# A change to a kernel

A Trainium2 kernel in raw Bass. Each change is traced through the code before it is run; then its result is given, and at the end why.

## The inputs

From the reference program:

~~~python
D_MODEL = 1024
BATCH = 1
SEQ = 256
DEPTH = 2
DN_ALPHA = (2.0 * DEPTH) ** 0.25
DN_BETA = (8.0 * DEPTH) ** -0.25
LN_EPS = 1e-5
RWKV_WIDTH = D_MODEL // 2
RWKV_HEAD = 64
RWKV_HEADS = RWKV_WIDTH // RWKV_HEAD
RWKV_W_RANK = 64
RWKV_A_RANK = 64
RWKV_G_RANK = 128
RWKV_GN_EPS = 1e-5 * RWKV_HEAD
RWKV_COLS = 3 * RWKV_WIDTH + RWKV_W_RANK + RWKV_A_RANK + RWKV_G_RANK
MLSTM_WIDTH = D_MODEL // 2
MLSTM_HEAD = 128
MLSTM_HEADS = MLSTM_WIDTH // MLSTM_HEAD
MLSTM_CONV = 4
MLSTM_CHUNK = 64
MLSTM_COLS = 4 * MLSTM_WIDTH + 2 * MLSTM_HEADS
FOX_HEAD = 64
FOX_HEADS = D_MODEL // FOX_HEAD
FOX_WIDTH = FOX_HEADS * FOX_HEAD
FOX_QBLOCK = 128
FOX_COLS = 4 * FOX_WIDTH + FOX_HEADS
PEER_HEADS = 8
PEER_NKEYS = 128
PEER_EXPERTS = PEER_NKEYS * PEER_NKEYS
PEER_TOPK = 16
PEER_DKEY = 256
PEER_DHALF = PEER_DKEY // 2
PEER_TOKBLOCK = 128
kernel_name = 'hybrid_rwkv7_mlstm_fox_peer'
~~~

The reference program's inputs, by name, type and shape:

~~~text
x: float32 [1, 256, 1024]
l0_w_in: float32 [1024, 3848]
l0_rwkv_mu: float32 [1792]
l0_rwkv_w0: float32 [512]
l0_rwkv_w_up: float32 [64, 512]
l0_rwkv_a0: float32 [512]
l0_rwkv_a_up: float32 [64, 512]
l0_rwkv_g_up: float32 [128, 512]
l0_rwkv_k_k: float32 [512]
l0_rwkv_k_a: float32 [512]
l0_rwkv_r_k: float32 [8, 64]
l0_rwkv_ln_g: float32 [8, 64]
l0_rwkv_ln_b: float32 [8, 64]
l0_mlstm_conv_w: float32 [4, 1024]
l0_mlstm_conv_b: float32 [1024]
l0_mlstm_ig_b: float32 [4]
l0_mlstm_fg_b: float32 [4]
l0_mlstm_hn_g: float32 [4, 128]
l0_mlstm_hn_b: float32 [4, 128]
l0_w_out: float32 [1024, 1024]
l0_ln1_g: float32 [1024]
l0_ln1_b: float32 [1024]
l0_peer_wq: float32 [1024, 2048]
l0_peer_k1: float32 [8, 128, 128]
l0_peer_k2: float32 [8, 128, 128]
l0_peer_u: float32 [16384, 1024]
l0_peer_v: float32 [16384, 1024]
l0_ln2_g: float32 [1024]
l0_ln2_b: float32 [1024]
l1_w_in: float32 [1024, 4112]
l1_fox_qn_g: float32 [16, 64]
l1_fox_kn_g: float32 [16, 64]
l1_fox_f_b: float32 [16]
l1_w_out: float32 [1024, 1024]
l1_ln1_g: float32 [1024]
l1_ln1_b: float32 [1024]
l1_peer_wq: float32 [1024, 2048]
l1_peer_k1: float32 [8, 128, 128]
l1_peer_k2: float32 [8, 128, 128]
l1_peer_u: float32 [16384, 1024]
l1_peer_v: float32 [16384, 1024]
l1_ln2_g: float32 [1024]
l1_ln2_b: float32 [1024]
~~~

## The kernel

This version passes the check below. Parts that the changes do not touch are left out, as marked.

~~~python
from contextlib import ExitStack
import concourse.bass as bass
from concourse import mybir
F32 = mybir.dt.float32
U32 = mybir.dt.uint32
ALU = mybir.AluOpType
ACT = mybir.ActivationFunctionType
AX_X = mybir.AxisListType.X
P = 128
D = 1024
SEQ = 256
NB = SEQ // P
KT = D // P
ALPHA = 4.0 ** 0.25
LN_EPS = 1e-5
RW = 512
RH, RN = 8, 64
RT = RW // P
CH = 64
NCH = SEQ // CH
RWKV_COLS = 3 * RW + 64 + 64 + 128
MW = 512
MH, MN = 4, 128
LEVELS = [2, 4, 8, 16, 32]
FH, FN = 16, 64
STEPS = FH // 2
EH = 8
NK = 128
TOPK = 16
SLOTS = EH * TOPK
GROUPS = 4
PAIRS = tuple((2 * g, 2 * g + 2) for g in range(GROUPS))
FIRST_PAIR, LATER = PAIRS[:1], PAIRS[1:]
FIRST_GROUPS = ((0, 1), (1, 2)) + PAIRS[1:]
RING = 10
DIAGS = 8
HEADS_FIRST = 3
NPAIRS = SLOTS // 2
PE_LAG, ROW_LAG = 1, 2
def first_pairs(g, hook):
    return 0 if g == 0 else int(hook in (2, 5)) if g == 1 else 1
def later_pairs(g, hook):
    return 1
def tail_pairs(hook):
    return int(hook in (0, 1, 2, 4, 5, 6))
def routed_pairs(g, hook):
    return int((8 * g + hook) % 3 != 2)
def pairs_before_exp(g):
    return sum(routed_pairs(j, i) for j in range(g + 1) for i in range(8 if j < g else 6))
NEW_PAIRS, EARLY_PAIRS = 2, 2
RMS_PAIRS = 2
OUT_PAIRS, NORM_PAIRS = 1, 3
QUERY_PAIRS = 1
def strip_pairs(i):
    return 1
def attention_pairs(s):
    return 2 if s < STEPS else 0
def on_vector(n, s):
    return False
def row_orders():
    pe, dve = {}, {}
    for n in range(2 * NB):
        for s in range(SLOTS):
            rows = dve if on_vector(n, s) else pe
            rows[(n, s)] = len(rows)
    return pe, dve
PE_ROW, DVE_ROW = row_orders()
def rows_before(rows, n):
    return sum(1 for m, _ in rows if m < n)
def gates_before(n, h):
    groups = FIRST_GROUPS if n == 0 else PAIRS
    earlier = len(FIRST_GROUPS) + (n - 1) * GROUPS if n else 0
    return earlier + next(i for i, (h0, h1) in enumerate(groups) if h0 <= h < h1) + 1
STRIP = 256
WRING = 3
BIG = 3.0e38
def unit_heads():
    return [(b, 2 * q + odd) for b in range(NB) for odd in range(2) for q in range(RH // 2)]
UNITS = unit_heads()
UNIT = {bh: u for u, bh in enumerate(UNITS)}
def parameter_rows():
    rows, at = {}, 0
    for name, n in (("mu", RWKV_COLS // P), ("w0", RT), ("a0", RT), ("k_k", RT), ("k_a", RT), ("r_k", RT),
                    ("ln_g", RT), ("ln_b", RT), ("conv_w", 4 * 8), ("conv_b", 8), ("hn_g", MH), ("hn_b", MH),
                    ("qn_g", 8), ("kn_g", 8)):
        rows[name] = (at, n)
        at += n
    return rows, at
def attention_plan(b):
    order = []
    for s in range(STEPS + 2):
        if s < STEPS:
            order += [("att", FH * b + 2 * s), ("att", FH * b + 2 * s + 1)]
        if 1 <= s < STEPS + 1:
            order.append(("att_turn", STEPS * b + s - 1))
        if s >= 2 and (s - 2) % 4 == 3:
            order.append(("att_out", 2 * b + (s - 2) // 4))
    return order
NORMS = [(0, 0), (0, 1), (1, 0), (2, 0), (1, 1), (2, 1), (3, 0), (3, 1)]
NORM_LOADS = [sum(NORMS[i][0] != NORMS[i - 1][0] for i in range(1, e + 1)) + 1 for e in range(len(NORMS))]
def bank_plan():
    plan = [("rwkv_in", 14), ("lora_w", 2), ("lora_a", 2), ("lora_g", 2), ("kk_norm", 2),
            ("conv_in", 8), ("bonus", 2), ("token_turn", 6), ("scores", 16), ("ab", 4), ("gates_in", 1), ("vo_in", 4)]
    for m in LEVELS:
        plan.append(("inv_t", 4))
        plan.append(("inv_d", 4))
    plan += [("mrow_turn", 1), ("mv_turn", 2), ("mx_row", 2), ("qk", 4)]
    for c in range(NCH):
        plan += [("y_turn", NB)] * (c == NCH - 1)
        plan += [("seq_x", 1), ("seq_u", 1)] + ([("seq_s", 1)] if c < NCH - 1 else []) + [("seq_y", 1)]
        if c < NB:
            plan.append(("hnum", 2))
    plan += [("y_turn", NB), ("mix_out", 4)]
    plan += [("x_turn", 2), ("peer_q", 1), ("x_turn", 2), ("peer_s", 1), ("peer_q", 2), ("peer_s", 1)]
    for h in range(1, EH):
# ... lines 116 to 118 left out
    for b in range(NB):
        plan += [("experts", 2), ("x_turn", 2), ("fox_f", 1), ("fox_qk", 4), ("fox_v", 2), ("fox_og", 2), ("fox_rms", 4)]
        plan += [(name, 1) for name, _ in attention_plan(b)]
        plan += [("o_turn", 2), ("mix_out", 2), ("x_turn", 2)] + [("peer_q", 1), ("peer_s", 1)] * GROUPS
    plan += [("experts", 2)]
    return plan
def build(nc, T, out):
    ROWS, NROWS = parameter_rows()
    ctx = ExitStack()
    with ctx:
        def sb(name, shape, dt=F32):
            return ctx.enter_context(nc.sbuf_tensor(name, shape, dt))
        sems = {}
        def S(name):
            if name not in sems:
                sems[name] = ctx.enter_context(nc.semaphore(name))
            return sems[name]
        psum = ctx.enter_context(nc.psum_tensor("psum", [P, 8, 512], F32))
# ... lines 137 to 160 left out
        def bank(name, k):
            return psum[:, bank_of[(name, k)], :]
        def claim(pe, name, k):
            if former[(name, k)]:
                before, i = former[(name, k)]
                pe.wait_ge(S(before + "_taken"), i + 1)
            return bank(name, k)
        def await_filled(eng, name, k):
            eng.wait_ge(S("banks_filled"), fills[(name, k)])
        def full(eng, name, k):
            await_filled(eng, name, k)
            return bank(name, k)
        ident = sb("ident", [P, P])
        pair_ones = sb("pair_ones", [P, P])
        ones = sb("ones", [P, SEQ])
        masks = sb("masks", [P, D])
        score_mask = masks[:, 0:2 * P].rearrange("p (g n) -> p g n", g=2)
        level_mask = masks[:, 2 * P:8 * P].rearrange("p (g n) -> p g n", g=6)
        acc = masks[:]
        early = sb("early", [P, 4 * P])
        causal_st, level_one = early[:, 0:3 * P], early[:, 3 * P:4 * P]
        causal_ts = sb("causal_ts", [P, SEQ + P])
        iota16 = sb("iota16", [P, TOPK])
        pars = sb("pars", [P, P])
        one_mu = sb("one_mu", [P, RWKV_COLS // P])
        kn8 = sb("kn8", [P, 8])
        small = pars[:, NROWS:NROWS + 4]
        cexp = sb("cexp", [P, 6])
        def par(name, i=0):
            at, n = ROWS[name]
            return pars[:, at + i:at + i + 1]
        xres = sb("xres", [P, NB, D])
        xT = sb("xT", [P, KT, SEQ])
        ln_par = sb("ln_par", [P, 2, D])
        lnst = sb("lnst", [P, NB, 12])
        lnmv = sb("lnmv", [P, NB, 2])
        lnrs = sb("lnrs", [P, NB])
        wring = sb("wring", [P, WRING, KT, STRIP])
        ARENA = 36352
        A = sb("arena", [P, ARENA])
        def cut(at, n):
            assert at + n <= ARENA, (at, n)
            return A[:, at:at + n]
        strips = []
        def add_strips(w, c0, c1, name, first, per):
            for i, c in enumerate(range(c0, c1, STRIP)):
                n = min(STRIP, c1 - c)
                laid = T[w][c // STRIP] if n == STRIP else T[w + "_rest"]
                strips.append((laid.rearrange("p (k n) -> p k n", k=KT),
                               n, name, first + (int(i * per) if per < 1 else (i + 1) * per - 1)))
        M0 = RWKV_COLS
        add_strips("l0_w_in", 0, M0, "rwkv_in", 0, 2)
        add_strips("l0_w_in", M0, M0 + 2 * MW, "conv_in", 0, 2)
        add_strips("l0_w_in", M0 + 4 * MW, M0 + 4 * MW + 2 * MH, "gates_in", 0, 1)
        add_strips("l0_w_in", M0 + 2 * MW, M0 + 4 * MW, "vo_in", 0, 1)
        add_strips("l0_w_out", 0, D, "mix_out", 0, 1)
        add_strips("l0_peer_wq", 0, 2048, "peer_q", 1, 1)
        for b in range(NB):
            strips.append((T["l1_w_in_rest"].rearrange("p (k n) -> p k n", k=KT), P, "fox_f", b))
            add_strips("l1_w_in", 0, 2 * D, "fox_qk", 4 * b, 0.5)
            add_strips("l1_w_in", 2 * D, 3 * D, "fox_v", 2 * b, 0.5)
            add_strips("l1_w_in", 3 * D, 4 * D, "fox_og", 2 * b, 0.5)
            add_strips("l1_w_out", 0, D, "mix_out", 4 + 2 * b, 0.5)
            add_strips("l1_peer_wq", 0, 2048, "peer_q", EH + 1 + 4 * b, 0.5)
        strip_at = [0]
        def next_strip(pe):
            n = strip_at[0]
            strip_at[0] += 1
            pe.wait_ge(S(f"strip_loaded{n % WRING}"), 16 * (n // WRING + 1))
            return wring[:, n % WRING]
        R = cut(0, 14 * SEQ)
        r_all, k_all, v_all = cut(0, 1024), cut(1024, 1024), cut(2048, 1024)
# ... lines 233 to 235 left out
        AR = cut(8704, 2048).rearrange("p (t b two n) -> p t b two n", t=RT, b=NB, two=2)
# ... lines 237 to 241 left out
        SC = cut(15872, 8192).rearrange("p (u f n) -> p u f n", u=16, f=4)
        a_all, logw, cumw, pinv, pprev, pfull, kk_all, tmp = (cut(24064 + 1024 * i, 1024) for i in range(8))
        DT, Tm, LM = (cut(26112 + 2048 * i, 2048).rearrange("p (u n) -> p u n", u=16) for i in range(3))
        DC = cut(24064, 2048).rearrange("p (two u n) -> p two u n", two=2, u=16)
# ... lines 246 to 251 left out
        h_tok = mq_all
        yT = cut(28160, 2048).rearrange("p (k n) -> p k n", k=KT)
        mr = sb("mrows", [P, 6, SEQ])
        pend = sb("pend", [P, RT, NCH])
        gcol = sb("gcol", [P, 4 * MH])
        stat = sb("stat", [P, 4, 16])
        dcol = sb("dcol", [P, 8])
        ring = cut(0, RING * 2 * D).rearrange("p (j n) -> p j n", j=RING)
        behind = lambda at, n: cut(RING * 2 * D + at, n)
        sc1 = behind(0, 2048).rearrange("p (i n) -> p i n", i=16)
        keyT = behind(2048, 2048).rearrange("p (i n) -> p i n", i=16)
# ... lines 263 to 288 left out
        SQ = behind(8192, 2048).rearrange("p (t n) -> p t n", t=16)
        lg = behind(8192, 2 * 512).rearrange("p (j q n) -> p j q n", j=2, q=2)
        probT = behind(9216, 2 * 512).rearrange("p (j q s n) -> p j q s n", j=2, q=2, s=2)
        oT = behind(12288, D).rearrange("p (t n) -> p t n", t=KT)
        fz, fl, fc = mr[:, 0, 0:P], mr[:, 0, P:SEQ], mr[:, 1, :]
        amin, asum, arec = mr[:, 3, 0:32], mr[:, 3, 32:64], mr[:, 3, 64:96]
        class Steps:
            def __init__(self, eng, name):
                self.eng, self.sem, self.n = eng, S(name), 0
            def then(self, ins):
                ins.then_inc(self.sem, 1)
                self.n += 1
            def settle(self):
                self.eng.wait_ge(self.sem, self.n)
# ... lines 303 to 305 left out
        def _(sp):
            used = [0]
            def load_strips(n):
                for _ in range(n):
                    i = used[0]
                    used[0] += 1
                    src, w, _, _ = strips[i]
                    if i >= WRING:
                        await_filled(sp, strips[i - WRING][2], strips[i - WRING][3])
                    sp.dma_start(wring[:, i % WRING, :, 0:w], src).then_inc(S(f"strip_loaded{i % WRING}"), 16)
            sp.dma_start(xT[:], T["x_t"]).then_inc(S("xT_loaded"), 16)
            load_strips(2)
# ... lines 318 to 323 left out
            def load_ln(e):
                name = ("l0_ln1", "l0_ln2", "l1_ln1", "l1_ln2")[NORMS[e][0]]
                if e:
                    sp.wait_ge(S("x_normed"), e)
                sp.dma_start(ln_par[:, 0, :], T[name + "_g"].partition_broadcast(P)).then_inc(S("ln_loaded"), 16)
                sp.dma_start(ln_par[:, 1, :], T[name + "_b"].partition_broadcast(P)).then_inc(S("ln_loaded"), 16)
            def load_keys(l):
                sp.dma_start(keyT, T[f"l{l}_peer_keys"]).then_inc(S("keys_loaded"), 16)
            load_ln(0)
            load_strips(16 + WRING - 3)
            await_filled(sp, "seq_y", NCH - 1)
            load_keys(0)
            load_strips(6 - WRING)
            load_ln(2)
            load_strips(6)
            load_strips(WRING)
            await_filled(sp, "peer_s", EH)
            load_keys(1)
            for b in range(NB):
                load_strips(17 - WRING * (b == 0))
                load_ln(3 + 2 * b)
                load_strips(4 + 8)
# ... lines 346 to 351 left out
        def _(pool):
# ... lines 353 to 364 left out
            st.then(pool.iota(iota16[:], pattern=[[1, TOPK]], base=0, channel_multiplier=0,
                              allow_small_or_imprecise_dtypes=True))
            st.settle()
            def keep(ap, pattern, base, mult, op=ALU.is_ge, fill=0.0):
                st.then(pool.affine_select(out=ap, in_=ap, compare_op=op, fill=fill, base=base, pattern=pattern,
                                           channel_multiplier=mult))
# ... lines 371 to 401 left out
            def gather(l, b):
                n = 2 * l + b
                for s in range(SLOTS):
# ... lines 405 to 407 left out
                    if g >= RING:
# ... lines 409 to 411 left out
                        else:
                            pool.wait_ge(S("half_sums1"), DVE_ROW[former_slot] + 1)
                    pool.indirect_dma_start(out=ring[:, g % RING, :], out_offset=None, in_=T[f"l{l}_peer_uv"],
                                            in_offset=bass.IndirectOffsetOnAxis(ap=eid[:, b, s:s + 1], axis=0)
                                            ).then_inc(S(f"row{g % RING}"), 16)
            for l in range(2):
                for b in range(NB):
                    gather(l, b)
        @block.tensor
        def _(pe):
            mm, tp = nc.tensor.matmul, nc.tensor.transpose
            filled, nth = [0], {}
            def done(ins, name):
                assert fills[(name, nth.get(name, 0))] == filled[0] + 1
                nth[name] = nth.get(name, 0) + 1
                filled[0] += 1
                ins.then_inc(S("banks_filled"), 1)
            def turn_x(first, b):
                for half in range(2):
                    ps = claim(pe, "x_turn", first + half).rearrange("p (k n) -> p k n", k=4)
                    for q in range(4):
                        c = (4 * half + q) * P
                        last = tp(ps[:, q, :], xres[:, b, c:c + P], ident[:])
                    done(last, "x_turn")
            def project(ps, w, c0, cols, tok=slice(0, SEQ)):
                for k in range(KT):
                    last = mm(ps, w[:, k, c0:c0 + cols], xT[:, k, tok], start=(k == 0), stop=(k == KT - 1))
                return last
            def mixer0():
                pe.wait_ge(S("xT_loaded"), 16)
                def two_tiles_a_strip(name, n):
                    for t in range(n):
                        if t % 2 == 0:
                            w = next_strip(pe)
                        done(project(claim(pe, name, t)[:, 0:SEQ], w, P * (t % 2), P), name)
                two_tiles_a_strip("rwkv_in", 14)
# ... lines 448 to 451 left out
                for name, lo, hi, up, low in (("lora_w", 0, 64, waup, xwa), ("lora_a", 64, 128, waup, xwa),
                                              ("lora_g", 0, 128, gup, xg)):
                    for half in range(2):
                        ps = claim(pe, name, half)
                        for q in range(2):
                            t = 2 * half + q
                            last = mm(ps[:, q * SEQ:(q + 1) * SEQ], up[lo:hi, t * P:(t + 1) * P], low[lo:hi, :],
                                      start=True, stop=True)
                        done(last, name)
                def head_sums(name, ready):
                    pe.wait_ge(S("head_products"), ready)
                    for half in range(2):
                        done(mm(claim(pe, name, half), pair_ones[:], tmp[:, half * 512:(half + 1) * 512],
                                start=True, stop=True), name)
                head_sums("kk_norm", 1)
                two_tiles_a_strip("conv_in", 8)
# ... lines 468 to 475 left out
                for u in range(16):
# ... lines 477 to 480 left out
                    c = t * SEQ + b * P
                    mm(ps[:, 0:256], beta_all[lo:lo + 64, c:c + P], ar, start=True, stop=True)
                    done(mm(ps[:, 256:512], kappa_all[lo:lo + 64, c:c + P], ar, start=True, stop=True), "scores")
                for g in range(4):
                    ps = claim(pe, "ab", g).rearrange("p (u n) -> p u n", u=4)
                    for q in range(4):
# ... lines 487 to 490 left out
                        last = mm(ps[:, q, :], AR[lo:lo + 64, t, b, 0, :], beta_all[lo:lo + 64, c:c + P],
                                  start=True, stop=True)
                    done(last, "ab")
                w = next_strip(pe)
                ps = claim(pe, "gates_in", 0)
                project(ps[0:MH, 0:SEQ], w, 0, MH)
                done(project(ps[0:MH, SEQ:2 * SEQ], w, MH, MH), "gates_in")
                for t in range(4):
                    w = next_strip(pe)
                    ps = claim(pe, "vo_in", t)
                    for q in range(2):
                        last = project(ps[:, q * SEQ:(q + 1) * SEQ], w, P * q, P)
                    done(last, "vo_in")
                for i, m in enumerate(LEVELS):
                    last_level = m == LEVELS[-1]
                    for g in range(4):
                        pe.wait_ge(S("merge_ready"), 4 * i + g + 1)
                        ps = claim(pe, "inv_t", 4 * i + g)[:, 0:4 * CH].rearrange("p (u n) -> p u n", u=4)
                        for q in range(4):
                            last = mm(ps[:, q, :], LM[:, 4 * g + q, :], DC[:, 0, 4 * g + q, :], start=True, stop=True)
                        done(last, "inv_t")
                    for g in range(4):
# ... lines 513 to 515 left out
                        for q in range(4):
                            u = 4 * g + q
                            if not last_level:
                                mm(ps[:, 0, q, :], DT[:, u, :], Tc[:, u, :], start=True, stop=True)
                            last = mm(ps[:, 1, q, :], Tm[:, u, :], DC[:, 1, u, :], start=True, stop=True)
                        done(last, "inv_d")
                pe.wait_ge(S("m_rows"), 1)
# ... lines 523 to 533 left out
                for i in range(2):
                    ps = claim(pe, "mx_row", i)
                    for q in range(2):
                        h = 2 * i + q
                        last = mm(ps[:, q * SEQ:(q + 1) * SEQ], ident[0:MH, h:h + 1].to_broadcast([MH, P]),
                                  mr[0:MH, 4, :], start=True, stop=True)
                    done(last, "mx_row")
                for h in range(MH):
                    ps = claim(pe, "qk", h)
                    q, k = mq_all[:, h * SEQ:(h + 1) * SEQ], mk_all[:, h * SEQ:(h + 1) * SEQ]
                    mm(ps[:, 0:SEQ], k[:, 0:P], q, start=True, stop=True)
                    done(mm(ps[:, SEQ:SEQ + P], k[:, P:SEQ], q[:, P:SEQ], start=True, stop=True), "qk")
                def values(b):
                    for i in range(2):
                        pe.wait_ge(S("qk_taken"), 2 * i + 2)
                        ps = claim(pe, "hnum", 2 * b + i).rearrange("p (q n) -> p q n", q=2)
                        for q in range(2):
                            h = 2 * i + q
                            for s in range(b + 1):
                                c = b * P if s == 0 else SEQ
                                last = mm(ps[:, q, 0:MN + 1], scT[:, h, c:c + P], vaug[:, s, h, 0:MN + 1],
                                          start=(s == 0), stop=(s == b))
                        done(last, "hnum")
                def turn_heads(k, src, b, sem, n):
                    pe.wait_ge(S(sem), n)
                    ps = claim(pe, "y_turn", k).rearrange("p (t n) -> p t n", t=RT)
                    for t in range(RT):
                        last = tp(ps[:, t, :], src[:, b * 512 + t * P:b * 512 + (t + 1) * P], ident[:])
                    done(last, "y_turn")
                pe.wait_ge(S("inv_d_taken"), 4 * len(LEVELS))
                for c in range(NCH):
# ... lines 565 to 575 left out
                    for h in range(RH):
                        last = mm(ps[rows, h * RN:(h + 1) * RN], DT[rows, UNIT[(b, h)], rows],
                                  seq_x[rows, h * RN:(h + 1) * RN], start=True, stop=True)
                    done(last, "seq_u")
                    pe.wait_ge(S("seq_u_taken"), c + 1)
                    if c < NCH - 1:
                        ps = claim(pe, "seq_s", c).rearrange("p (t n) -> p t n", n=RN)
                        for h in range(RH):
                            t, hp = h // 2, 64 * (h % 2)
                            cols = slice(h * RN, (h + 1) * RN)
                            mm(ps[hp:hp + 64, t, :], kappa_tok[rows, b, cols], v_tok[rows, b, cols], start=True, stop=False)
                            last = mm(ps[hp:hp + 64, t, :], beta_tok[rows, b, cols], seq_u[rows, cols], start=False, stop=True)
                        done(last, "seq_s")
                    ps = claim(pe, "seq_y", c)
                    chunk_rows(c, ps, 1, [(3, v_tok[:, b, :]), (1, seq_u)], "seq_y")
                    if c < NB:
                        values(c)
                def project_out(ps, w, ks, first, end):
                    for b in range(NB):
                        for k in ks:
                            last = mm(ps[:, b * STRIP:(b + 1) * STRIP], yT[:, k, b * P:(b + 1) * P], w[:, k, :],
                                      start=first and (b, k) == (0, ks[0]), stop=end and (b, k) == (NB - 1, ks[-1]),
                                      skip_group_check=True)
                    return last
                pe.wait_ge(S("h_mixed"), 1)
                begun = []
                for i in range(WRING):
                    if i == WRING - 1:
                        for b in range(NB):
                            turn_heads(2 + b, y_tok, b, "y_normed", 1 + b)
                    w = next_strip(pe)
                    ps = claim(pe, "mix_out", i)
                    project_out(ps, w, range(RT, KT), True, False)
                    begun.append((ps, w))
                pe.wait_ge(S("mixed"), 1)
                for ps, w in begun:
                    done(project_out(ps, w, range(0, RT), False, True), "mix_out")
                w = next_strip(pe)
                done(project_out(claim(pe, "mix_out", WRING), w, range(0, KT), True, True), "mix_out")
            def chunk_rows(c, ps, which, products, name):
                b, lo = c // 2, CH * (c % 2)
                rows = slice(lo, lo + CH)
                def on_state(h, start, stop):
                    hp = 64 * (h % 2)
                    return mm(ps[rows, h * RN:(h + 1) * RN], AR[hp:hp + 64, h // 2, b, which, rows],
                              states[(c - 1) % 2][hp:hp + 64, h // 2, :], start=start, stop=stop, skip_group_check=True)
                last_far = max(h for h in range(RH) if 64 * (h % 2) != lo)
                opened = False
                for h in range(RH):
                    near = c > 0 and 64 * (h % 2) == lo
                    if near:
                        on_state(h, not opened, False)
                        opened = True
                    for i, (f, rhs) in enumerate(products):
                        last = mm(ps[rows, h * RN:(h + 1) * RN], SC[rows, UNIT[(b, h)], f, rows],
                                  rhs[rows, h * RN:(h + 1) * RN], start=not opened,
                                  stop=(c == 0 and h == RH - 1 and i == len(products) - 1), skip_group_check=True)
                        opened = True
                if c:
                    last.then_inc(S("row_tile_done"), 1)
                    far_waits[0] += 1
                    pe.wait_ge(S("row_tile_done"), far_waits[0])
                    for h in range(RH):
                        if 64 * (h % 2) != lo:
                            last = on_state(h, False, h == last_far)
                done(last, name)
            far_waits = [0]
            def score_keys(ps, q0, js, queries):
                for i, j in enumerate(js):
                    last = mm(ps[:, q0 + i, :], queries(j), keyT[:, (j % 2) * EH + j // 2, :], start=True, stop=True)
                return last
            def peer_scores0(ex):
                def queries(k, w, tok):
                    ps = claim(pe, "peer_q", k)
                    n = tok.stop - tok.start
                    for q in range(2):
                        last = project(ps[:, q * n:(q + 1) * n], w, P * q, P, tok)
                    done(last, "peer_q")
                def scores(k, h, blocks):
                    ps = claim(pe, "peer_s", k).rearrange("p (q n) -> p q n", q=4)
                    for i, b in enumerate(blocks):
                        last = score_keys(ps, 2 * i, (2 * h, 2 * h + 1), lambda j: qT[:, j, b * P:(b + 1) * P])
                    done(last, "peer_s")
                w = next_strip(pe)
                for b in range(NB):
                    pe.wait_ge(S("x_normed"), 1 + b)
# ... lines 662 to 669 left out
                queries(1, w, slice(P, SEQ))
                queries(2, next_strip(pe), slice(0, SEQ))
                pe.wait_ge(S("peer_q_taken"), 2)
                scores(1, 0, [1])
                for h in range(1, EH):
                    if h < EH - 1:
                        queries(h + 2, next_strip(pe), slice(0, SEQ))
                    pe.wait_ge(S("peer_q_taken"), h + 2)
                    scores(h + 1, h, range(NB))
                    if h >= HEADS_FIRST - 1:
                        ex.pairs(2 if h <= HEADS_FIRST else 4)
            def feature_strips(name, k, b, between):
                ps = claim(pe, name, k)
                for i in range(2):
                    w = next_strip(pe)
                    for q in range(2):
                        c = (2 * i + q) * P
                        last = project(ps[:, c:c + P], w, P * q, P, slice(b * P, (b + 1) * P))
                    if i:
                        done(last, name)
                    between(i)
            def token_strips(name, k, lhs, between):
                ps = claim(pe, name, k)
                for i in range(2):
                    w = next_strip(pe)
                    for kt in range(KT):
                        last = mm(ps[:, i * STRIP:(i + 1) * STRIP], lhs(kt), w[:, kt, :], start=(kt == 0), stop=(kt == KT - 1))
                    if i:
                        done(last, name)
                    between(i)
            class Experts:
                def __init__(self, n):
                    self.n, self.done, self.begun, self.ps = n, 0, False, None
                def row(self, s):
                    n, g = self.n, SLOTS * self.n + s
                    k = PE_ROW[(n, s)]
                    if not self.begun:
                        self.ps = [claim(pe, "experts", 2 * n + c) for c in range(2)]
                    pe.wait_ge(S("diags_made"), k + 1)
                    pe.wait_ge(S(f"row{g % RING}"), 16 * (g // RING + 1))
                    for c in range(2):
                        last = mm(self.ps[c], diag[k % DIAGS], ring[:, g % RING, D + c * 512:D + (c + 1) * 512],
                                  start=not self.begun, stop=True, skip_group_check=True)
                    last.then_inc(S("pe_rows"), 1)
                    self.begun = True
                def pair(self, q):
                    for s in (2 * q, 2 * q + 1):
                        if (self.n, s) in PE_ROW:
                            self.row(s)
                def pairs(self, count):
                    for p in range(self.done, min(self.done + count, NPAIRS)):
                        if p >= PE_LAG:
                            self.pair(p - PE_LAG)
                    self.done = min(self.done + count, NPAIRS)
                def finish(self):
                    self.pairs(NPAIRS)
                    for p in range(NPAIRS - PE_LAG, NPAIRS):
                        self.pair(p)
            def mixer1(b, ex):
# ... lines 729 to 731 left out
                pe.wait_ge(S("x_turn_taken"), 6 + 4 * b)
                done(project(claim(pe, "fox_f", b)[:, 0:P], next_strip(pe), 0, P, tok), "fox_f")
                ex.pairs(EARLY_PAIRS - PE_LAG)
                for i in range(4):
# ... lines 736 to 740 left out
                for i in range(4):
                    pe.wait_ge(S("squares"), 4 * b + i + 1)
                    done(mm(claim(pe, "fox_rms", 4 * b + i), pair_ones[:], SQ[:, 4 * i:4 * i + 4, :].rearrange("p t n -> p (t n)"),
                            start=True, stop=True), "fox_rms")
                ex.pairs(RMS_PAIRS)
                pe.wait_ge(S("qk_normed"), 4 * (b + 1))
                pe.wait_ge(S("decay_rows"), b + 1)
                w = P * (b + 1)
                for s in range(STEPS + 2):
                    if s < STEPS:
                        ps = [claim(pe, "att", FH * b + 2 * s + q)[:, 0:w] for q in range(2)]
                        for q in range(2):
                            lo = 64 * q
                            mm(ps[q], qc[lo:lo + 64, s, :], kc[lo:lo + 64, s, 0:w], start=True, stop=False)
                        for q in range(2):
                            h, lo = 2 * s + q, 64 * q
                            done(mm(ps[q], ident[lo:lo + 64, lo + h:lo + h + 1].to_broadcast([64, P]),
                                    fc[lo:lo + 64, 0:w], start=False, stop=True), "att")
                    ex.pairs(attention_pairs(s))
                    if 1 <= s < STEPS + 1:
# ... lines 761 to 780 left out
            def mixer1_tail(b, ex):
# ... lines 782 to 789 left out
                for i in range(2):
                    token_strips("mix_out", 4 + 2 * b + i, lambda kt: oT[:, kt, :], lambda j: ex.pairs(OUT_PAIRS))
                ex.pairs(NORM_PAIRS)
                pe.wait_ge(S("x_normed"), 4 + 2 * b)
# ... lines 794 to 818 left out
        def _(act):
            st = Steps(act, "scalar_step")
            af = nc.scalar.activation
            def taken(ins, name):
                ins.then_inc(S(name + "_taken"), 1)
            def copy(out_, in_):
                return nc.scalar.copy(out_, in_)
            ZERO, ONE, EPS_LN, EPS_RWKV, EPS_FOX = (cexp[:, i:i + 1] for i in range(5))
            def root(ready, n, ap, bias, scale, sem):
                act.wait_ge(S(ready), n)
                af(ap, ap, ACT.Sqrt, bias=bias, scale=scale).then_inc(S(sem), 1)
            def ln_root(e):
                root("ln_var", e + 1, lnmv[:, NORMS[e][1], 1:2], EPS_LN, 1.0, "ln_std")
            def take_x(first, b):
                for half in range(2):
                    ps = full(act, "x_turn", first + half)
                    taken(copy(xT[:, 4 * half:4 * half + 4, b * P:(b + 1) * P], ps.rearrange("p (k n) -> p k n", k=4)),
                          "x_turn")
# ... lines 837 to 909 left out
                def turned(k, half, b):
                    g, bias = (("ln_g", "ln_b"), ("hn_g", "hn_b"))[half]
                    ps = full(act, "y_turn", k)
                    for t in range(RT):
                        last = af(yT[:, 4 * half + t, b * P:(b + 1) * P], ps[:, t * P:(t + 1) * P], ACT.Identity,
                                  bias=par(bias, t), scale=par(g, t))
                    taken(last, "y_turn")
# ... lines 917 to 932 left out
                def queries(k, h, tok):
                    n = tok.stop - tok.start
                    taken(copy(qT[:, 2 * h:2 * h + 2, tok], full(act, "peer_q", k)[:, 0:2 * n].rearrange("p (q n) -> p q n", q=2)),
                          "peer_q")
                def scores(k, h, b0, b1):
                    nb = b1 - b0
                    ps = full(act, "peer_s", k)[:, 0:2 * nb * P].rearrange("p (b q n) -> p b q n", b=nb, q=2)
                    taken(copy(sc[:, b0:b1, 2 * h:2 * h + 2, :], ps), "peer_s")
# ... lines 941 to 947 left out
                def head(h):
                    if h < EH - 1:
                        queries(h + 2, h + 1, slice(0, SEQ))
                    scores(h + 1, h, 0, NB)
# ... lines 952 to 968 left out
                def __init__(self, n):
                    self.n, self.b, self.done = n, n % NB, 0
# ... lines 971 to 988 left out
                def pairs(self, count):
                    for p in range(self.done, min(self.done + count, NPAIRS)):
                        self.pair(p)
                    self.done = min(self.done + count, NPAIRS)
                def finish(self):
                    self.pairs(NPAIRS)
            gates_begun = [0]
            def gates(n, groups, meanwhile):
                for g, (h0, h1) in enumerate(groups):
                    for i in range(6):
                        meanwhile(g, i)
                    gate_exp(n, h0, h1)
                    for i in range(6, 8):
                        meanwhile(g, i)
            def gate_exp(n, h0, h1):
                gates_begun[0] += 1
                act.wait_ge(S("gate_shifted"), gates_begun[0])
                x = gate[:, n % NB, TOPK * h0:TOPK * h1]
                af(x, x, ACT.Exp).then_inc(S("gate_exp"), 1)
# ... lines 1008 to 1011 left out
                def strip_step(i):
                    ex.pairs(strip_pairs(i))
                    for g, (h0, h1) in enumerate(held):
                        if pairs_before_exp(g) == i + 1:
                            gate_exp(2, h0, h1)
# ... lines 1017 to 1072 left out
                def take_queries(g):
                    ps = full(act, "peer_q", EH + 1 + 4 * b + g).rearrange("p (q n) -> p q n", q=4)
                    taken(copy(qT1[:, 4 * g:4 * g + 4, :], ps), "peer_q")
                def take_scores(g):
                    ps = full(act, "peer_s", EH + 1 + 4 * b + g).rearrange("p (q n) -> p q n", q=4)
                    taken(copy(sc1[:, 4 * g:4 * g + 4, :], ps), "peer_s")
                taking = iter([(take_queries, 1), (take_scores, 1), (take_queries, 2), (take_scores, 2), (take_queries, 3),
                               (take_scores, 3)])
                def meanwhile(g, i):
                    if tail_pairs(i):
                        ex.pairs(1)
                        take, g = next(taking)
                        take(g)
# ... lines 1086 to 1108 left out
        def _(dve):
            v = nc.vector
            st = Steps(dve, "vector_step")
            tt, ts, stt = v.tensor_tensor, v.tensor_scalar, v.scalar_tensor_tensor
            def go(ins):
                st.then(ins)
                st.settle()
            def taken(ins, name):
                ins.then_inc(S(name + "_taken"), 1)
            def half_stats(b, c):
                st.then(v.bn_stats(lnst[:, b, 6 * c:6 * c + 6], halves(b)[c]))
            def layer_norm(e, known=0):
                b = NORMS[e][1]
                parts = halves(b)
                dve.wait_ge(S("ln_loaded"), 32 * NORM_LOADS[e])
                for c in range(known, 2):
                    half_stats(b, c)
                st.settle()
                v.bn_aggr(lnmv[:, b, :], lnst[:, b, :]).then_inc(S("ln_var"), 1)
                x, mean, rstd = xres[:, b, :], lnmv[:, b, 0:1], lnrs[:, b:b + 1]
                dve.wait_ge(S("ln_var"), e + 1)
                go(stt(x, x, mean, ln_par[:, 0, :], ALU.subtract, ALU.mult))
                dve.wait_ge(S("ln_std"), e + 1)
                go(v.reciprocal(rstd, lnmv[:, b, 1:2]))
                stt(x, x, rstd, ln_par[:, 1, :], ALU.mult, ALU.add).then_inc(S("x_normed"), 1)
                dve.wait_ge(S("x_normed"), e + 1)
# ... lines 1135 to 1143 left out
                v.tensor_reduce(ss, q, AX_X, ALU.add).then_inc(S("head_var"), 1)
# ... lines 1145 to 1147 left out
            def log_sigmoid(z, t, o, ready, logged, n=1):
                stt(t, z, -1.0, z, ALU.mult, ALU.max).then_inc(S(ready), 1)
                dve.wait_ge(S(logged), n)
                go(stt(o, z, 0.0, t, ALU.min, ALU.subtract))
# ... lines 1152 to 1181 left out
            def mixer0():
# ... lines 1183 to 1269 left out
                def merge_operand(i, g):
                    us = slice(4 * g, 4 * g + 4)
                    tt(LM[:, us, :], SC[:, us, 0, :], wide(level_mask[:, i + 1, :]), ALU.mult).then_inc(S("merge_ready"), 1)
# ... lines 1273 to 1308 left out
                for c in range(NCH):
# ... lines 1310 to 1322 left out
                        mlstm_values(c)
                    if c == NB - 1:
                        dve.wait_ge(S("hnum_taken"), 4)
                        head_norm(h_tok, mk_all, 0, NB * MH, MN, 1, "h_normed")
                    if c == NB:
                        ym = cut(29184, 1024)
                        dve.wait_ge(S("y_turn_taken"), 2)
                        tt(ym, ym, mo_all, ALU.mult).then_inc(S("h_mixed"), 1)
                    if c >= NB:
                        n = c - NB
                        dve.wait_ge(S("seq_y_taken"), NB * (n + 1))
                        head_norm(y_tok[:, n * 512:(n + 1) * 512], y_scratch[:, n * 512:(n + 1) * 512], n * RH, RH, RN, 2 + n,
                                  "y_normed")
                for b in range(NB):
                    block_of = lambda x: x.rearrange("p (t n) -> p t n", t=RT)[:, :, b * P:(b + 1) * P]
                    yr = block_of(cut(28160, 1024))
                    dve.wait_ge(S("y_turn_taken"), 3 + b)
                    go(tt(yr, yr, block_of(bonus_all), ALU.add))
                    go(tt(yr, yr, block_of(g_all), ALU.mult))
                dve.sem_inc(S("mixed"), 1)
                for i in range(4):
                    ps = full(dve, "mix_out", i).rearrange("p (b n) -> p b n", b=NB)
                    x = xres[:, :, i * STRIP:(i + 1) * STRIP]
                    if i == 0:
                        dve.wait_ge(S("x_loaded"), 16)
                    taken(stt(x, x, ALPHA, ps, ALU.mult, ALU.add), "mix_out")
                    if i == 1:
                        dve.wait_ge(S("mix_out_taken"), 2)
                        for b in range(NB):
                            half_stats(b, 0)
                dve.wait_ge(S("mix_out_taken"), 4)
                for b in range(NB):
                    layer_norm(b, 1)
            y_scratch = cut(25088, 1024)
            def halves(b):
                return [xres[:, b, c * 512:(c + 1) * 512] for c in range(2)]
            def top16(src, scratch, vals, idx, n, between):
                for i in range(n):
                    st.then(v.max(vals[:, i, 0:8], src[:, i, :]))
                between()
                st.settle()
                for i in range(n):
                    st.then(v.max_index(idx[:, i, 0:8], vals[:, i, 0:8], src[:, i, :]))
                    st.then(v.match_replace(scratch[:, i, :], vals[:, i, 0:8], src[:, i, :], -BIG))
                between()
                st.settle()
                for i in range(n):
                    st.then(v.max(vals[:, i, 8:16], scratch[:, i, :]))
                between()
                st.settle()
                for i in range(n):
                    st.then(v.max_index(idx[:, i, 8:16], vals[:, i, 8:16], scratch[:, i, :]))
                st.settle()
            gates_done = [0]
            def route(l, b, groups, between):
                vv = v16.rearrange("p (h two) k -> p h two k", two=2)
                iv = i16.rearrange("p (h two) k -> p h two k", two=2)
                cv = cand.rearrange("p h (i j) -> p h i j", i=TOPK)
                scratch, cscratch = scr.rearrange("p (i n) -> p i n", i=4), scr.rearrange("p (h n) -> p h n", h=2)
                iota = iota16[:].unsqueeze(1).unsqueeze(1)
                down = lambda x: x.unsqueeze(3).to_broadcast([P, nh, TOPK, TOPK])
                across = lambda x: x.unsqueeze(2).to_broadcast([P, nh, TOPK, TOPK])
                for g, (h0, h1) in enumerate(groups):
                    nh = h1 - h0
                    hooks = iter(range(8))
                    meanwhile = lambda: between(g, next(hooks))
                    hs, js, slots = slice(0, nh), slice(2 * h0, 2 * h1), slice(TOPK * h0, TOPK * h1)
# ... lines 1390 to 1417 left out
            class Stream:
                def __init__(self, n):
                    self.n, self.b, self.done = n, n % NB, 0
                    self.added = rows_before(DVE_ROW, n)
                def dot(self, s):
                    g = SLOTS * self.n + s
                    dve.wait_ge(S(f"row{g % RING}"), 16 * (g // RING + 1))
                    u = ring[:, g % RING, 0:D]
                    v.tensor_tensor_reduce(out=u, in0=u, in1=xres[:, self.b, :], scale=1.0, scalar=0.0, op0=ALU.mult,
                                           op1=ALU.add, accum_out=hid[:, self.b, s:s + 1]).then_inc(S("dots_done"), 1)
                def spend(self, q):
                    for s in (2 * q, 2 * q + 1):
                        if (self.n, s) in DVE_ROW:
                            dve.wait_ge(S("weights"), SLOTS * self.n + s + 1)
                            self.add(s)
                def add(self, s):
                    k, g = DVE_ROW[(self.n, s)], SLOTS * self.n + s
                    w = ga[:, self.b, s:s + 1]
                    for c in range(2):
                        part = acc[:, c * 512:(c + 1) * 512]
                        row = ring[:, g % RING, D + c * 512:D + (c + 1) * 512]
                        if k == self.added:
                            ts(part, row, w, None, ALU.mult).then_inc(S(f"half_sums{c}"), 1)
                        else:
                            dve.wait_ge(S(f"half_sums{c}"), k)
                            stt(part, row, w, part, ALU.mult, ALU.add).then_inc(S(f"half_sums{c}"), 1)
                def pairs(self, count):
                    for p in range(self.done, min(self.done + count, NPAIRS)):
                        self.dot(2 * p)
                        self.dot(2 * p + 1)
                        if p >= ROW_LAG:
                            self.spend(p - ROW_LAG)
                    self.done = min(self.done + count, NPAIRS)
                def finish(self):
                    self.pairs(NPAIRS)
                    for p in range(NPAIRS - ROW_LAG, NPAIRS):
                        self.spend(p)
                def combine(self):
                    n = self.n
                    dve.wait_ge(S("pe_rows"), rows_before(PE_ROW, n + 1))
                    for c, x in enumerate(halves(self.b)):
                        taken(stt(x, x, ALPHA, bank("experts", 2 * n + c), ALU.mult, ALU.add), "experts")
                    dve.wait_ge(S("experts_taken"), 2 * n + 2)
                    if rows_before(DVE_ROW, n + 1) > self.added:
                        for c, x in enumerate(halves(self.b)):
                            dve.wait_ge(S(f"half_sums{c}"), rows_before(DVE_ROW, n + 1))
                            st.then(tt(x, x, acc[:, c * 512:(c + 1) * 512], ALU.add))
                        st.settle()
            def mixer1(b, ex):
                def decay_sizes():
                    dve.wait_ge(S("fox_f_taken"), b + 1)
                    stt(fl, fz, -1.0, fz, ALU.mult, ALU.max).then_inc(S("f_abs"), 1)
                def meanwhile(g, i):
                    ex.pairs(routed_pairs(g, i))
                    if (g, i) == (0, 4):
                        decay_sizes()
# ... lines 1474 to 1491 left out
                def mixed(half):
                    hs, cs = slice(16 * b + 8 * half, 16 * b + 8 * half + 8), slice(512 * half, 512 * half + 512)
                    o = ogs[:, cs].rearrange("p (h n) -> p h n", n=FN)
                    dve.wait_ge(S("exped"), 16 * b + 8 * half + 8)
                    go(v.reciprocal(arec[:, hs], asum[:, hs]))
                    dve.wait_ge(S("fox_og_taken"), 2 * b + half + 1)
                    go(tt(o, o, arec[:, hs].unsqueeze(2).to_broadcast([P, 8, FN]), ALU.mult))
                    taken(tt(o, full(dve, "att_out", 2 * b + half).rearrange("p (h n) -> p h n", n=FN), o, ALU.mult), "att_out")
# ... lines 1500 to 1511 left out
            def mixer1_tail(b, ex):
                for i in range(2):
                    ex.pairs(2 * OUT_PAIRS)
                    x = xres[:, b, i * 512:(i + 1) * 512]
                    taken(stt(x, x, ALPHA, full(dve, "mix_out", 4 + 2 * b + i), ALU.mult, ALU.add), "mix_out")
                    dve.wait_ge(S("mix_out_taken"), 5 + 2 * b + i)
                    half_stats(b, i)
                layer_norm(3 + 2 * b, 2)
                ex.pairs(NORM_PAIRS)
                ex.pairs(QUERY_PAIRS)
                route(1, b, FIRST_PAIR, lambda g, i: ex.pairs(tail_pairs(i)))
            mixer0()
            ex = Stream(0)
            def meanwhile(g, i):
                if g == 1 and i == 0:
                    ex.pairs(2)
                ex.pairs(first_pairs(g, i))
# ... lines 1529 to 1548 left out
def kernel(**inputs):
# ... lines 1550 to 1585 left out
    for name, value in laid.items():
        a = _np.ascontiguousarray(value)
        arrays[name] = a
        T[name] = nc.dram_tensor(name, a.shape, mybir.dt.from_np(a.dtype), kind="ExternalInput").ap()
    out = nc.dram_tensor("out", (1, SEQ, D), F32, kind="ExternalOutput").ap()
# ... lines 1591 to 1594 left out
~~~

## The check

Each version is built for the chip and then run in the instruction-level simulator with its race detector on. The run must end, and the outputs must be finite and agree with the reference within bounds. A version can fail by a data race, a semaphore race, a deadlock, NaN or inf, wrong values, a read of memory that it has not written, or a refusal by the build. The simulator fills memory that was never written with NaN and refuses most reads of bytes that still belong to an earlier tile.

## Change 1, to the kernel above

~~~diff
--- before.py
+++ after.py
@@ -32,7 +32,7 @@
 PAIRS = tuple((2 * g, 2 * g + 2) for g in range(GROUPS))
 FIRST_PAIR, LATER = PAIRS[:1], PAIRS[1:]
 FIRST_GROUPS = ((0, 1), (1, 2)) + PAIRS[1:]
-RING = 10
+RING = 11
 DIAGS = 8
 HEADS_FIRST = 3
 NPAIRS = SLOTS // 2
@@ -72,7 +72,7 @@
     earlier = len(FIRST_GROUPS) + (n - 1) * GROUPS if n else 0
     return earlier + next(i for i, (h0, h1) in enumerate(groups) if h0 <= h < h1) + 1
 STRIP = 256
-WRING = 3
+WRING = 2
 BIG = 3.0e38
 def unit_heads():
     return [(b, 2 * q + odd) for b in range(NB) for odd in range(2) for q in range(RH // 2)]
@@ -196,7 +196,7 @@
         lnmv = sb("lnmv", [P, NB, 2])
         lnrs = sb("lnrs", [P, NB])
         wring = sb("wring", [P, WRING, KT, STRIP])
-        ARENA = 36352
+        ARENA = 38400
         A = sb("arena", [P, ARENA])
         def cut(at, n):
             assert at + n <= ARENA, (at, n)
@@ -610,8 +610,9 @@
                 pe.wait_ge(S("mixed"), 1)
                 for ps, w in begun:
                     done(project_out(ps, w, range(0, RT), False, True), "mix_out")
-                w = next_strip(pe)
-                done(project_out(claim(pe, "mix_out", WRING), w, range(0, KT), True, True), "mix_out")
+                for i in range(WRING, 4):
+                    w = next_strip(pe)
+                    done(project_out(claim(pe, "mix_out", i), w, range(0, KT), True, True), "mix_out")
             def chunk_rows(c, ps, which, products, name):
                 b, lo = c // 2, CH * (c % 2)
                 rows = slice(lo, lo + CH)
~~~

### Trace

1. Hunks in order.
 - `RING = 11` alters the ring slots, the semaphores `row{g % RING}`, and every `behind(at, n)` address, since that is `cut(RING * 2 * D + at, n)`.
 - `WRING = 2` alters the `wring` shape, the semaphores `strip_loaded{i % WRING}`, the counts in `load_strips` and the `begun` loop.
 - `ARENA = 38400` alters the arena's size and the bound in `cut`.
 - The last hunk turns one closing `mix_out` projection into a loop over `range(WRING, 4)`.

2. Space. A `wring` slot is 8 * 256 * 4 = 8192 bytes per partition, and one goes. The arena gains 2048 * 4 = 8192 bytes. The sum is unchanged. One `row` semaphore comes and one `strip_loaded` semaphore goes, so that count is unchanged too.

3. Do the strip counts still match? Layer 0 has 7 + 4 + 1 + 4 + 4 + 8 = 28 strips and each block of layer 1 has 1 + 8 + 4 + 4 + 4 + 8 = 29, so 86. The printed loads with WRING 3 sum to 85; `16 + WRING - 3` implies three strips before it, so one sits among the left-out lines 318 to 323. With that, WRING 2 gives 3 + 15 + 4 + 6 + 2 = 30, then 15 + 12, then 17 + 12: 86 again.

4. Can two slots starve PE? A strip i waits for the bank of strip i - 2. The banks with two strips, such as `fox_qk` 0 with strips 29 and 30, need strip 30, which is issued before strip 31 waits. At `mix_out`, strips 16 and 17 are loaded before the `seq_y` wait. PE holds both in `begun`, turns the heads at i = 1, waits for `mixed`, and fills `mix_out` 0 and 1. Strips 18 and 19 wait on exactly those fills, and the new loop takes banks 2 and 3. The fill order stays y_turn 2, 3, mix_out 0 to 3. No cycle appears.

5. The new loop's operands: `project_out(..., range(0, KT), True, True)` reads all of `yT` after `mixed`. In the old order `mix_out` 2 was opened earlier with `range(RT, KT)`; now it gets the full sum in one go, with start once and stop once. The value is the same, and DVE's `full(dve, "mix_out", i)` waits on the same fill.

6. Moved addresses. The base of `behind` goes from 10 * 2048 = 20480 to 22528. `keyT = behind(2048, 2048)` was 22528 to 24576 and is now 24576 to 26624. Who else owns those columns? `DC` is 24064 to 26112, `DT` starts at 26112, and `y_scratch = cut(25088, 1024)` is 25088 to 26112. Formerly `keyT` ended at 24576, below `y_scratch`.

7. When is `keyT` written? SP issues `await_filled(sp, "seq_y", NCH - 1)` and then `load_keys(0)`. That wait covers PE up to seq_y 3. The `DT` reads for `seq_u` 3 come earlier on PE, whose matmuls complete in program order by the Trainium skill's TensorE page, so that overlap is closed.

8. When is `y_scratch` used? At c = 3, n = 1, DVE runs `dve.wait_ge(S("seq_y_taken"), NB * (n + 1))`, that is 4, and then `head_norm(y_tok[...], y_scratch[:, 512:1024], ...)`, columns 25600 to 26112. A take of seq_y 3 can only follow its fill. So this use starts after the event that releases the key DMA, and both proceed at once.

9. Does anything order the two? SP waits on no `y_normed`, `y_turn` or `mixed` between the fill and `load_keys(0)`. DVE does not wait for `keys_loaded` in the printed c loop. The body of `head_norm` is partly left out, but the buffer is passed as its second argument and the printed `v.tensor_reduce(ss, q, AX_X, ALU.add)` fits squares held there. The Trainium skill's DMA page says only the full completion semaphore tells that data has landed, so the key write may land before, during or after the scratch work. Keys could be overwritten, or head variances spoiled.

10. Remaining places. The highest printed part behind the ring, `oT`, ends at 22528 + 12288 + 1024 = 35840, inside 38400. Lines 263 to 288 and the gather's slot wait are partly left out, so their addresses and counts are not settled here. The second key load follows `peer_s` EH being filled, after all layer 0 scores.

11. Ranking: strips, banks and space hold up. The shifted `keyT` overlaps `y_scratch` columns 25600 to 26112, with no wait between the SP-issued write and DVE's work for the second block. That is unordered on every schedule, and it is expected to be reported as a data race before any value is compared.

Verdict before the run: it fails with a data race (chance of passing: 5 in 100).

### Result

The version failed with a data race.

~~~text
RaceCondition: Single-core race (core 0)
WRITE(arena) without proper synchronization with prior op READ(arena) which is DVE instruction #250, but this WRITE is only synchronized with DVE instructions through #243. The current op is SDMA packets on HWDGE queue of SP (qSPDynamicHW) engines 0,1,2,3,4,5,6,7,8,9,10,11,12,13,14,15 (#26 on engine 0).
Prior Instruction I-11172 : DVE TensorReduce wait:S[vector_step]>=109 out=[dt.float32@stat_set+16:[[64, 128], [1, 8]]] in=[dt.float32@arena_set+25088:[[38400, 128], [64, 8], [1, 64]]] op=AluOpType.add axis=AxisListType.X  update:S[head_var]++1
Current Instruction I-95 :  SP DMACopy wait:S[banks_filled]>=133 out=[dt.float32@arena_set+24576:[[38400, 128], [1, 2048]]] in=[dt.float32@l0_peer_keys_set:[[2048, 128], [1, 2048]]] queue=qSPDynamicHW mode=Copy oob_is_err=True cce_op=AluOpType.bypass single_packet=False ant_dge_precooked=True  update:S[keys_loaded]+=16
~~~

## Trying a fix

Steps 6 to 9 found this fault. I-95, released at `banks_filled>=133`, writes arena 24576 to 26624; I-11172, DVE #250, reads 25088 to 25600, the first block's half of `y_scratch`. Both halves need covering, so the key load must follow a fill that comes after `mixed`.

~~~diff
--- before.py
+++ after.py
@@ -332,5 +332,5 @@
             load_ln(0)
             load_strips(16 + WRING - 3)
-            await_filled(sp, "seq_y", NCH - 1)
+            await_filled(sp, "mix_out", 0)
             load_keys(0)
             load_strips(6 - WRING)
~~~

PE fills `mix_out` 0 after `mixed`, which DVE raises after both head norms, their turns and the gating, so both halves of `y_scratch` are finished. Strips 16 and 17 are issued before the new wait, and strip 18 already waited for the same fill, so no cycle arises. Space and counts stay. The risk is a second overlap among the addresses of left-out lines that shifted with `RING`, or a wait there that assumed ten slots. Chance of passing: 82 in 100.

The patched version passed the check.

The run confirms the key load's order after both scratch halves, in the simulator only, not on a chip. It cures the fault with somewhat more order than needed: `sp.wait_ge(S("y_normed"), NB)` before the load looks enough. So the try's "must follow a fill that comes after `mixed`" asked for more than the fault does. Given up are the load's overlap with the head norms, which was the fault, and its overlap with the turns and gating, which was not; strip 18 already waited there. That strips 16 and 17 precede the wait rests on a strip inferred in lines 318 to 323.

## Why change 1 failed

The rule comes from the message: a write must be synchronized with prior reads of the same bytes. The fill of `seq_y` 3 does not prove that DVE has left `head_norm`, because PE did not wait for that work before it. The fill of `mix_out` 0 does, because PE waited for `mixed` first.

In the earlier passing kernel `keyT` ended at 24576, below the scratch, so the same wait sufficed.

A chip would be exposed as well: the fill wait does not cover this DVE work, and later scratch writes could overwrite keys. Wrong data on a chip is not run.

The trace in hindsight. Steps 6 to 9 decided it, and they hold.

The account is incomplete. Step 11 names "columns 25600 to 26112", the n = 1 half, but the overlap is all 1024 columns. The message names the n = 0 half, which steps 8 and 9 never tested. Step 5's "The value is the same" holds only up to rounding, since `mix_out` 2 now adds its products in another order. Step 3 inferred one strip in left-out lines, and step 9 inferred what `head_norm` does with its scratch; the message confirms the read of it. The patched version's pass supports, in the simulator, the strip counts, the new loop and the left-out addresses, though none was tested alone.

To carry over. When a ring grows and every buffer behind it shifts, compare each shifted range with the fixed `cut` ranges. For each overlap, check that the new writer's wait covers the old user's last access, directly or through an engine that itself waited for that access. For another engine's access, a PE fill is enough only in that second case.
